# A change to a kernel

A Trainium2 kernel in raw Bass. Each change is traced through the code before it is run; then its result is given, and at the end why.

## The inputs

From the reference program:

~~~python
D_MODEL = 1024
BATCH = 1
SEQ = 256
DEPTH = 1
HEAD_DIM = 64
H_SB = 6
H_MOBA = 5
H_DSA = 5
W_SB = H_SB * HEAD_DIM
W_MOBA = H_MOBA * HEAD_DIM
W_DSA = H_DSA * HEAD_DIM
MOBA_BLOCK = 256
MOBA_TOPK = 3
MOBA_Q_CHUNK = 64
DSA_TOPK_MAX = 256
IDX_HEADS = 8
IDX_DIM = 64
Q_BLOCK = 128
D_FF = -(-8 * D_MODEL // (3 * 256)) * 256
N_BRANCH = 3
D_IN = 3 * W_SB + 3 * W_MOBA + 3 * W_DSA + IDX_HEADS * IDX_DIM + IDX_DIM + IDX_HEADS + N_BRANCH * D_MODEL
RMS_EPS = 1e-6
NEG_BIG = -1e30
ALIBI_HEADS = H_MOBA + H_DSA
kernel_name = "hybrid_sb_moba_dsa_adaln_sandwich"
_drawn_inputs = setup_inputs
def setup_inputs(seed: int = 0) -> dict:
    key = jax.random.key(seed)
    ks = jax.random.split(key, 16)
    nrm = lambda k, shape, s: jax.random.normal(k, shape, jnp.float32) * s
    L, D = DEPTH, D_MODEL
    return {
        "x": nrm(ks[0], (BATCH, SEQ, D), 1.0),
        "c": nrm(ks[1], (BATCH, D), 1.0),
        "w_ada": nrm(ks[2], (L, D, 6 * D), 0.5 * D ** -0.5),
        "b_ada": nrm(ks[3], (L, 6 * D), 0.01),
        "g_pre_mix": 1.0 + nrm(ks[4], (L, D), 0.02),
        "g_post_mix": 1.0 + nrm(ks[5], (L, D), 0.02),
        "w_in": nrm(ks[6], (L, D, D_IN), D ** -0.5),
        "b_gate": nrm(ks[7], (L, N_BRANCH * D), 0.01),
        "w_proj_sb": nrm(ks[8], (L, W_SB, D), W_SB ** -0.5),
        "w_proj_moba": nrm(ks[9], (L, W_MOBA, D), W_MOBA ** -0.5),
        "w_proj_dsa": nrm(ks[10], (L, W_DSA, D), W_DSA ** -0.5),
        "w_o": nrm(ks[11], (L, D, D), D ** -0.5),
        "g_pre_ffn": 1.0 + nrm(ks[12], (L, D), 0.02),
        "g_post_ffn": 1.0 + nrm(ks[13], (L, D), 0.02),
        "w_up": nrm(ks[14], (L, D, 2 * D_FF), D ** -0.5),
        "w_down": nrm(ks[15], (L, D_FF, D), D_FF ** -0.5),
    }
def setup_inputs(seed=0):
    import zlib
    import numpy as np
    out = dict(_drawn_inputs(seed))
    spreads = {}
    factors = {'b_ada': 2.875,
     'g_pre_mix': 2.873,
     'g_post_mix': 8.0,
     'b_gate': 21.505,
     'g_pre_ffn': 22.579,
     'g_post_ffn': 33.176}
    for name, (base, spread) in spreads.items():
        noise = np.random.default_rng([zlib.crc32(name.encode()), seed]).standard_normal(out[name].shape)
        drawn = base * np.exp(spread * noise) if base else spread * noise
        out[name] = __import__('jax').numpy.asarray(drawn.astype(out[name].dtype))
    for name, factor in factors.items():
        out[name] = (out[name] * factor).astype(out[name].dtype)
    return out
~~~

## The kernel

This version passes the check below. Parts that the changes do not touch are left out, as marked.

~~~python
from contextlib import ExitStack
import concourse.bass as bass
from concourse import mybir
F32 = mybir.dt.float32
F32R = mybir.dt.float32r
ALU = mybir.AluOpType
ACT = mybir.ActivationFunctionType
AX_X = mybir.AxisListType.X
P = 128
D = 1024
KC = D // P
S = 256
TT = S // P
HD = 64
H_SB, H_MB, H_DS, H_IX = 6, 5, 5, 8
# ... lines 16 to 19 left out
SCALE = HD ** -0.5
MASKED = -1e30
TAKEN = -3e38
SLOPES = [2.0 ** (-8.0 * (i + 1) / (H_MB + H_DS)) for i in range(H_MB + H_DS)]
CAUSAL = 3 * P
BANK = 512
# ... lines 26 to 28 left out
T_QIX, T_KIX, T_QMB, T_KMB, T_QSB, T_KSB, T_QDS, T_KDS, T_END = 0, 4, 5, 8, 11, 14, 17, 20, 23
V_MB, V_SB, V_DS = 0, W_MB, W_MB + W_SB
GATE_BLOCKS = 3 * D // BANK
MIX_BLOCKS = [(O_KIX, HD + H_IX), (O_QIX, W_IX), (O_QMB, W_MB), (O_KMB, W_MB), (O_VMB, W_MB),
# ... lines 33 to 35 left out
PROJ_COLS = 256
N_PROJ = D // PROJ_COLS
B_PROJ = N_MIX
B_WO = B_PROJ + N_PROJ
B_FFN = B_WO + 2
# ... lines 41 to 44 left out
    def features(b, tile, cols, base=0):
# ... lines 46 to 64 left out
UNITS = mix_units()
N_UNITS = len(UNITS)
# ... lines 67 to 92 left out
SOFT_NO = {n: i for i, n in enumerate(n for n in range(N_HEADS) if HEADS[n][0] != "sb")}
SB_NO = {n: i for i, n in enumerate(n for n in range(N_HEADS) if HEADS[n][0] == "sb")}
# ... lines 95 to 97 left out
    return sum(1 for m in SB_NO if m < n)
def pieces_at():
    plan = {}
    for b in range(N_MIX):
        us = [n for n, u in enumerate(UNITS) if u[0] == b]
        for q in range(4):
# ... lines 104 to 113 stand in the diff
EARLY_GATES = SIGMOID_FROM - FIRST_GATE
# ... lines 115 to 124 stand in the diff
LOADS = {b: 1 for b in range(B_FFN)}
LOADS.update({b: 5 for b in range(B_PROJ, B_WO)})
def raw_arrivals():
    count, out = [0, 0], []
    for r, (kind, b, _) in enumerate(RAW):
        count[r % 2] += 16 * (1 if kind == "ada" else LOADS[b])
        out.append(count[r % 2])
# ... lines 132 to 138 stand in the diff
    with ctx:
        def sb(name, shape, dt=F32, scope=ctx):
            return scope.enter_context(nc.sbuf_tensor(name, shape, dt))
        def sem(name):
            return ctx.enter_context(nc.semaphore(name))
        raw = [sb(f"raw{i}", [P, KC * BANK]) for i in range(2)]
        whi = [sb(f"whi{i}", [P, KC * BANK], F32R) for i in range(2)]
        wlo = [sb(f"wlo{i}", [P, KC * BANK], F32R) for i in range(2)]
        xt = sb("xt", [P, TT, D])
        hhi = sb("hhi", [P, KC, S], F32R)
# ... lines 149 to 154 stand in the diff
        crep = sb("crep", [P, KC, 32])
        ccol = sb("ccol", [P, KC])
        csil = sb("csil", [P, KC])
        col = [sb(f"col{g}", [P, 16]) for g in range(3)]
        ssq = sb("ssq", [P, 8, 2])
        var, root_, rinv = (sb(name, [P, 8]) for name in ("var", "root", "rinv"))
        warm = sb("warm", [P, 1])
        mrow = sb("mrow", [P, 2, BANK])
        select = sb("select", [P, 4, P])
        mix = ExitStack()
        v = sb("v", [P, TT, D], scope=mix)
        qk = sb("qk", [P, 3 * KC, S], scope=mix)
# ... lines 167 to 190 left out
        ada_end = [sb(f"ada_end{i}", [P, KC * BANK], scope=start) for i in range(2)]
# ... lines 192 to 197 left out
        fsil = [sb(f"fsil{i}", [P, 2, S], scope=ffn) for i in range(2)]
        fhi = [sb(f"fhi{i}", [P, 2, S], F32R, scope=ffn) for i in range(2)]
        flo = [sb(f"flo{i}", [P, 2, S], F32R, scope=ffn) for i in range(2)]
        ffn.close()
        psum = ctx.enter_context(nc.psum_tensor("psum", [P, 8, BANK], F32))
        bank = [psum[:, i, :] for i in range(8)]
# ... lines 204 to 211 stand in the diff
        x_in, c_in, rows_in, stored = sem("x_in"), sem("c_in"), sem("rows_in"), sem("stored")
        rows_set, consts = sem("rows_set"), sem("consts")
        w_hi, w_lo = sem("w_hi"), sem("w_lo")
        units = sem("units")
        unit_read = sem("unit_read")
        gemv = sem("gemv")
        c_ready = sem("c_ready")
        act_step, dve_step = sem("act_step"), sem("dve_step")
        ss_ready, var_ready, sqrt_ready, xn_ready = sem("ss_ready"), sem("var_ready"), sem("sqrt_ready"), sem("xn_ready")
        x_turned, h_act, h_dve, h_hi, h_lo = sem("x_turned"), sem("h_act"), sem("h_dve"), sem("h_hi"), sem("h_lo")
        wix_turned, wix_ready, dve_scaled = sem("wix_turned"), sem("wix_ready"), sem("dve_scaled")
        m_ready, m_turned, col_ready, m_spread, gb_ready = (sem("m_ready"), sem("m_turned"), sem("col_ready"),
                                                           sem("m_spread"), sem("gb_ready"))
        bg_in, bg_turned, bg_ready = sem("bg_in"), sem("bg_turned"), sem("bg_ready")
        logits, relu_ready, score_added, score_masked, sel_ready = (sem("logits"), sem("relu_ready"),
                                                                   sem("score_added"), sem("score_masked"), sem("sel_ready"))
        z_ready, y_ready, max_ready, exp_ready, p_ready = sem("z_ready"), sem("y_ready"), sem("max_ready"), sem("exp_ready"), sem("p_ready")
        p_turned, pt_ready = sem("p_turned"), sem("pt_ready")
        ln_ready, sp_ready, sp_masked, sums, a_ready, a_masked = (sem("ln_ready"), sem("sp_ready"), sem("sp_masked"),
                                                                 sem("sums"), sem("a_ready"), sem("a_masked"))
        o_ready, o_hi, o_lo = sem("o_ready"), sem("o_hi"), sem("o_lo")
        sig_ready, gated, merged, m_hi, m_lo = sem("sig_ready"), sem("gated"), sem("merged"), sem("m_hi"), sem("m_lo")
        x_new = sem("x_new")
        up_done, down_done, silu_done, f_ready, f_hi, f_lo = (sem("up_done"), sem("down_done"), sem("silu_done"),
                                                             sem("f_ready"), sem("f_hi"), sem("f_lo"))
        d_hi, d_lo, up_hi, up_lo = sem("d_hi"), sem("d_lo"), sem("up_hi"), sem("up_lo")
        block = ctx.enter_context(nc.Block())
        x_dram = x.rearrange("b (t p) d -> p (b t) d", p=P)
        out_dram = out.rearrange("b (t p) d -> p (b t) d", p=P)
        ada_dram = w_ada.rearrange("l (p k) n -> p (l k) n", k=KC)
        in_dram = w_in.rearrange("l (k p) n -> p (l k) n", p=P)
# ... lines 243 to 248 stand in the diff
                return buf[:, 0:KC * n].rearrange("p (k n) -> p k n", n=n)
            if b < B_WO:
                return buf[:, 0:N_OCH * PROJ_COLS].rearrange("p (k n) -> p k n", n=PROJ_COLS)
            if b < B_FFN:
                return buf[:, :].rearrange("p (k n) -> p k n", n=D)
            return buf[:, :].rearrange("p (k n) -> p k n", n=BANK)
        def block_parts(b):
            if b < N_MIX or b >= B_FFN:
# ... lines 257 to 262 left out
        @block.sync
        def _(sp):
            sp.dma_start(ccol[:, :], c.rearrange("b (p k) -> p (b k)", k=KC)).then_inc(c_in, 16)
            for t in range(TT):
                sp.dma_start(xt[:, t, :], x_dram[:, t, :]).then_inc(x_in, 16)
            def load(r):
                kind, b, u = RAW[r]
                dst, arrived = raw[r % 2], raw_in[r % 2]
# ... lines 271 to 277 stand in the diff
                if kind == "ada":
                    sp.dma_start(dst[:, :].rearrange("p (k n) -> p k n", k=2),
                                 ada_dram[:, 2 * u:2 * u + 2, 4 * BANK * b:4 * BANK * (b + 1)]).then_inc(arrived, 16)
                elif b < N_MIX:
                    c0, n = MIX_BLOCKS[b]
                    sp.dma_start(block_view(dst, b), in_dram[:, :, c0:c0 + n]).then_inc(arrived, 16)
                elif b < B_WO:
                    c0 = PROJ_COLS * (b - B_PROJ)
                    view = block_view(dst, b)
                    cols = slice(c0, c0 + PROJ_COLS)
                    for w, k0, n, last in ((w_proj_sb, 0, 3, None), (w_proj_moba, 3, 2, 7), (w_proj_dsa, 5, 2, 8)):
                        sp.dma_start(view[:, k0:k0 + n, :],
                                     w[0, 0:n * P, cols].rearrange("(k p) n -> p k n", p=P)).then_inc(arrived, 16)
                        if last is not None:
                            sp.dma_start(view[0:HD, last, :], w[0, n * P:n * P + HD, cols]).then_inc(arrived, 16)
                else:
                    k0 = 4 * (b - B_WO)
                    sp.dma_start(block_view(dst, b), wo_dram[:, k0:k0 + 4, :]).then_inc(arrived, 16)
            def load_rows(g):
                if g == 0:
                    sp.wait_ge(rows_set, 2)
                else:
                    sp.wait_ge(m_ready, g)
                sp.dma_start(brow[0:P:32, :], b_ada[0, 4 * BANK * g:4 * BANK * (g + 1)].rearrange("(j n) -> j n", n=BANK)).then_inc(rows_in, 16)
                for w, j in GAIN_ROWS[g]:
                    sp.dma_start(grow[32 * j:32 * j + 33:32, :], w.rearrange("l (j n) -> (l j) n", j=2)).then_inc(rows_in, 16)
            GAIN_ROWS = [[(g_pre_mix, 2)], [(g_post_mix, 0)], [(g_pre_ffn, 0), (g_post_ffn, 2)]]
            sp.dma_start(bgr[:, :], b_gate.rearrange("l (k p) -> (l k) p", p=P)).then_inc(bg_in, 16)
# ... lines 306 to 318 stand in the diff
                    sp.wait_ge(w_hi, 4 * (B_WO + 1 + i))
                    sp.wait_ge(w_lo, 4 * (B_WO + 1 + i))
                else:
                    sp.wait_ge(up_hi, 4 * (i - 1))
                    sp.wait_ge(up_lo, 4 * (i - 1))
                for a in range(2):
                    sp.dma_start(view[:, :, a, :], up_dram[:, :, bass.ds(i * FSTEP + FF * a, FSTEP)]).then_inc(raw_in[slot], 16)
                if first:
                    sp.wait_ge(units, BLOCK_DONE[B_WO - 1])
                    sp.wait_ge(merged, KC)
                else:
                    sp.wait_ge(d_hi, i - 1)
                    sp.wait_ge(d_lo, i - 1)
                sp.dma_start(draw[slot][:, :, :], down_dram[:, bass.ds(2 * i, 2), :]).then_inc(down_in[slot], 16)
# ... lines 333 to 345 left out
        def _(pool):
# ... lines 347 to 354 left out
            pool.affine_select(out=ident[:, :], in_=ident[:, :], compare_op=ALU.not_equal, fill=1.0,
                               base=0, pattern=[[-1, P]], channel_multiplier=1).then_inc(consts, 1)
            pool.affine_select(out=tri[:, :], in_=tri[:, :], compare_op=ALU.is_ge, fill=0.0,
                               base=0, pattern=[[-1, P]], channel_multiplier=1).then_inc(consts, 1)
            pool.tensor_copy(dist[:, :], bufa[0][:, :].bitcast(mybir.dt.int32)).then_inc(consts, 1)
            pool.wait_ge(consts, 8)
            for c0 in (0, 2 * P):
                pool.affine_select(out=dist[:, c0:c0 + P], in_=dist[:, c0:c0 + P], compare_op=ALU.is_ge, fill=MASKED,
                                   base=0, pattern=[[-1, P]], channel_multiplier=1).then_inc(consts, 1)
            for u in range(N_UNITS):
                if u == LOGITS_LAST:
                    pool.wait_ge(score_added, TT * H_IX)
                    for c0 in (0, 2 * P):
                        pool.affine_select(out=score[:, c0:c0 + P], in_=score[:, c0:c0 + P], compare_op=ALU.is_ge, fill=MASKED,
                                           base=0, pattern=[[-1, P]], channel_multiplier=1).then_inc(score_masked, 1)
                if u in SECOND_AT and SECOND_AT[u] in SB_NO:
# ... lines 371 to 373 left out
                    for c0 in (0, 2 * P):
                        pool.affine_select(out=buft[n % 2][:, c0:c0 + P], in_=buft[n % 2][:, c0:c0 + P], compare_op=ALU.is_gt, fill=0.0,
                                           base=0, pattern=[[1, P]], channel_multiplier=-1).then_inc(a_masked, 1)
                if u in EXP_AT and EXP_AT[u] in SB_NO:
# ... lines 378 to 380 left out
                    for c0 in (0, 2 * P):
                        pool.affine_select(out=bufp[n % 2][:, c0:c0 + P], in_=bufp[n % 2][:, c0:c0 + P], compare_op=ALU.is_gt, fill=0.0,
                                           base=0, pattern=[[1, P]], channel_multiplier=-1).then_inc(sp_masked, 1)
# ... lines 384 to 391 left out
        def _(act):
# ... lines 393 to 397 left out
            def cut_hi(b, q):
                if q == 0:
                    r = RAW_OF_BLOCK[b]
                    act.wait_ge(raw_in[r % 2], RAW_ARRIVED[r])
# ... lines 402 to 405 left out
                act.activation(block_view(whi[b % 2], b)[0:p, k0:k1, :], block_view(raw[r % 2], b)[0:p, k0:k1, :],
                               ACT.Copy).then_inc(w_hi, 1)
            def square_sum(j, n, src, squares):
                act.activation(squares, src, ACT.Square, accum_out=ssq[:, j, n:n + 1]).then_inc(ss_ready, 1)
            def root(j):
                act.wait_ge(var_ready, j + 1)
# ... lines 412 to 427 stand in the diff
                    act.activation(hhi[:, 4 * half:4 * half + 4, tokens], hx[:, t, 4 * half:4 * half + 4, :],
                                   ACT.Copy).then_inc(h_hi, 1)
            def take_unit(u):
                b, what, c0, n, dest = UNITS[u]
                src = bank[B_UNIT + u % 2]
                act.wait_ge(units, u + 1)
                if what == "index keys and weights":
                    act.activation(qk[0:HD, dest, :], src[0:HD, 0:S], ACT.Copy)
                    act.activation(qk[HD:2 * HD, dest, :], src[0:HD, 0:S], ACT.Copy)
                    ins = act.activation(wixt[HD:n, :], src[HD:n, 0:S], ACT.Copy)
                elif what == "features":
                    scale = SCALE if T_QSB <= dest < T_KSB else 1.0
                    ins = act.activation(qk[0:n, dest, :], src[0:n, 0:S], ACT.Copy, scale=scale)
                elif what == "values":
                    ins = act.activation(v[:, dest[0], dest[1]:dest[1] + n], src[:, 0:n], ACT.Copy)
                else:
                    if u == FIRST_GATE:
                        act.wait_ge(bg_ready, 1)
                    ins = act.activation(gates[:, dest, :], src[:, 0:S], ACT.Sigmoid if u >= SIGMOID_FROM else ACT.Identity,
                                         bias=bgc[:, dest:dest + 1])
                ins.then_inc(unit_read, 1)
# ... lines 449 to 451 left out
            load_roots()
            act.wait_ge(x_in, 16 * TT)
            for t in range(TT):
                for n in range(2):
                    cols = slice(BANK * n, BANK * (n + 1))
# ... lines 457 to 471 stand in the diff
                    if h >= 2:
                        act.wait_ge(score_added, TT * (h - 1))
                    act.activation(bufp[h % 2][:, :], bank[B_Z + h % 3][:, 0:CAUSAL], ACT.Relu).then_inc(relu_ready, 1)
                if u in EXP_AT and EXP_AT[u] in SOFT_NO:
                    n = EXP_AT[u]
# ... lines 477 to 483 left out
                    for t, (c0, c1) in enumerate(((0, P), (P, CAUSAL))):
                        ins = act.activation(bufp[n % 2][:, c0:c1], bufa[n % 2][:, c0:c1], ACT.Exp,
                                             scale=SLOPES[2 * h + (branch == "ds")],
                                             bias=smax[:, n % 2, t:t + 1], accum_out=ssum[:, n % 2, t:t + 1])
# ... lines 488 to 551 left out
            def norm_y(k, t):
                j = 2 + 2 * t if k == 0 else 6 + t
                for n in range(2):
# ... lines 555 to 558 left out
                    square_sum(j, n, bank[B_Y[k][t] + n][:, :], squares[n])
                root(j)
            def norm_new_x(t):
                for n in range(2):
                    act.wait_ge(x_new, 2 * t + n + 1)
                    square_sum(3 + 2 * t, n, xt[:, t, BANK * n:BANK * (n + 1)], squares[n])
                root(3 + 2 * t)
            squares = [f[:, :, :].rearrange("p j n -> p (j n)") for f in fsil]
            for q in range(4):
                cut_up_hi(0, 1, q, True)
# ... lines 569 to 577 stand in the diff
                act.activation(fsil[slot][:, j, :], bank[2 * (1 - slot) + j][:, 0:S], ACT.Silu).then_inc(silu_done, 1)
            def f_part(i, slot, j):
                act.wait_ge(f_ready, 2 * i + j + 1)
                act.activation(fhi[slot][:, j, :], fsil[slot][:, j, :], ACT.Copy).then_inc(f_hi, 1)
            def step(i, slot, first, last):
                if not last:
# ... lines 584 to 604 left out
        def _(dve):
# ... lines 606 to 610 left out
            def cut_lo(b, q):
# ... lines 612 to 614 left out
                dve.tensor_tensor(block_view(wlo[b % 2], b)[0:p, k0:k1, :], block_view(raw[r % 2], b)[0:p, k0:k1, :],
                                  block_view(whi[b % 2], b)[0:p, k0:k1, :].bitcast(F32), ALU.subtract).then_inc(w_lo, 1)
            def inverse_root(j, meanwhile=lambda: None):
                v, r, t = var[:, j:j + 1], rinv[:, j:j + 1], root_[:, j:j + 1]
                dve.wait_ge(ss_ready, 2 * j + 1)
                then(dve.tensor_scalar(v, ssq[:, j, 0:1], 1.0 / D, EPS, ALU.mult, ALU.add))
                dve.wait_ge(ss_ready, 2 * j + 2)
                dve.scalar_tensor_tensor(v, ssq[:, j, 1:2], 1.0 / D, v, ALU.mult, ALU.add).then_inc(var_ready, 1)
                meanwhile()
                dve.wait_ge(sqrt_ready, j + 1)
                then(dve.reciprocal(r, t))
                then(dve.tensor_scalar(t, v, r, r, ALU.mult, ALU.mult))
                then(dve.tensor_scalar(t, t, -0.5, 1.5, ALU.mult, ALU.add))
# ... lines 628 to 649 stand in the diff
                lo, hi = mrow[0:HD, g % 2, :], mrow[HD:P, g % 2, :]
                if g == 0:
                    ins = dve.scalar_tensor_tensor(hi, hi, 1.0, grow[HD:P, :], ALU.add, ALU.mult)
                elif g == 1:
                    ins = dve.tensor_tensor(lo, lo, grow[0:HD, :], ALU.mult)
                else:
                    dve.scalar_tensor_tensor(lo, lo, 1.0, grow[0:HD, :], ALU.add, ALU.mult)
                    ins = dve.tensor_tensor(hi, hi, grow[HD:P, :], ALU.mult)
                then(ins)
                dve.sem_inc(m_ready, 1)
            def columns(g):
                dve.wait_ge(m_turned, g + 1)
                then(dve.tensor_copy(col[g][:, :].rearrange("p (j c) -> p j c", j=4),
                                     bank[B_ROWS[g]][:, :].rearrange("p (c j r) -> p j c r", c=4, j=4)[:, :, :, 0]))
                dve.sem_inc(col_ready, 1)
            then(dve.memset(select[:, :, :], 0.0))
            for j in range(4):
                ins = dve.memset(select[32 * j:32 * j + 1, j, :], 1.0)
            then(ins)
            dve.wait_ge(c_ready, 1)
            dve.tensor_copy(crep[:, :, :], csil[:, :, None].to_broadcast([P, KC, 32])).then_inc(c_ready, 1)
            for t in range(TT):
                inverse_root(t)
            dve.wait_ge(consts, 7)
            for t in range(TT):
# ... lines 675 to 686 stand in the diff
                for b, q in PIECES_AT.get(u, []):
                    cut_lo(b, q)
                if u == 3:
                    dve.wait_ge(wix_turned, 1)
                    then(dve.tensor_copy(wix[:, :, :], bank[B_ADA][:, 0:TT * H_IX].rearrange("p (t h) -> p t h", t=TT)))
                    dve.sem_inc(wix_ready, 1)
                if u in LOGITS_AT:
                    h = LOGITS_AT[u]
                    dve.wait_ge(relu_ready, h + 1)
                    if h:
                        dve.wait_ge(score_added, TT * h)
                    for t, (c0, c1) in enumerate(((0, P), (P, CAUSAL))):
                        w = wix[:, t, h:h + 1]
                        if h == 0:
                            ins = dve.tensor_scalar(score[:, c0:c1], bufp[0][:, c0:c1], w, 0.0, ALU.mult, ALU.add)
                        else:
                            ins = dve.scalar_tensor_tensor(score[:, c0:c1], bufp[h % 2][:, c0:c1], w, score[:, c0:c1],
# ... lines 704 to 711 left out
                if u in NORM_AT and NORM_AT[u] in SOFT_NO:
# ... lines 713 to 716 left out
                    for t, (c0, c1) in enumerate(((0, P), (P, CAUSAL))):
                        ins = dve.tensor_scalar(bufp[n % 2][:, c0:c1], bufp[n % 2][:, c0:c1], ssum[:, n % 2, t:t + 1], None, ALU.mult)
# ... lines 719 to 730 left out
                if u in SCORES_AT and SCORES_AT[u] in SOFT_NO:
# ... lines 732 to 740 left out
                    for t, (c0, c1) in enumerate(((0, P), (P, CAUSAL))):
                        ins = dve.reduce_max(smax[:, n % 2, t:t + 1], bufa[n % 2][:, c0:c1], AX_X)
                    then(ins)
                    dve.tensor_scalar(smax[:, n % 2, :], smax[:, n % 2, :], -slope, None, ALU.mult).then_inc(max_ready, 1)
                if u in ROUND_AT:
# ... lines 746 to 750 left out
                    for t, c0, c1 in halves:
                        ins = dve.max(top8[:, t, :], src[:, c0:c1])
                    then(ins)
                    for t, c0, c1 in halves:
                        ins = dve.match_replace(work[:, c0:c1], top8[:, t, :], src[:, c0:c1], TAKEN)
# ... lines 756 to 787 left out
            def add_residual(k, t):
                j = 2 + 2 * t if k == 0 else 6 + t
                halves = [slice(BANK * n, BANK * (n + 1)) for n in range(2)]
                def gain(n):
                    dve.wait_ge(ss_ready, 2 * j + n + 1)
                    ins = dve.tensor_tensor(xn[:, t, halves[n]], bank[B_Y[k][t] + n][:, :], gb[k + 1][:, halves[n]], ALU.mult)
# ... lines 794 to 798 left out
                for n in range(2):
                    dve.wait_ge(dve_scaled, 2 * (2 * k + t) + n + 1)
                    dve.scalar_tensor_tensor(xt[:, t, halves[n]], xn[:, t, halves[n]], rinv[:, j:j + 1], xt[:, t, halves[n]],
                                             ALU.mult, ALU.add).then_inc(x_new, 1)
            def cut_up_lo(i, slot, q):
                dve.wait_ge(up_hi, 4 * i + q + 1)
                dve.tensor_tensor(block_view(wlo[slot], B_FFN)[:, 2 * q:2 * q + 2, :], block_view(raw[slot], B_FFN)[:, 2 * q:2 * q + 2, :],
                                  block_view(whi[slot], B_FFN)[:, 2 * q:2 * q + 2, :].bitcast(F32), ALU.subtract).then_inc(up_lo, 1)
            def cut_down_lo(i, slot):
                dve.wait_ge(d_hi, i + 1)
                dve.tensor_tensor(dlo[slot][:, :, :], draw[slot][:, :, :], dhi[slot][:, :, :].bitcast(F32), ALU.subtract).then_inc(d_lo, 1)
            for q in range(4):
                cut_up_lo(0, 1, q)
# ... lines 812 to 821 stand in the diff
                dve.tensor_tensor(fsil[slot][:, j, :], bank[2 * (1 - slot) + j][:, S:2 * S], fsil[slot][:, j, :], ALU.mult).then_inc(f_ready, 1)
            def f_rest(i, slot, j):
                dve.wait_ge(f_hi, 2 * i + j + 1)
                dve.tensor_tensor(flo[slot][:, j, :], fsil[slot][:, j, :], fhi[slot][:, j, :].bitcast(F32), ALU.subtract).then_inc(f_lo, 1)
            def step(i, slot, last):
# ... lines 827 to 844 left out
            for t in range(TT):
                add_residual(1, t)
        @block.tensor
        def _(pe):
            def three(dst, a, b, first, last):
# ... lines 850 to 874 stand in the diff
                    mm = pe.transpose(bank[B_ROWS[g]][:, P * n:P * (n + 1)], mrow[:, g % 2, P * n:P * (n + 1)], ident[:, :])
                mm.then_inc(m_turned, 1)
            def spread_rows(g):
                if g == 1:
                    pe.wait_ge(o_lo, N_HEADS)
                else:
                    pe.wait_ge(gb_ready, 2)
                for n in range(2):
                    j = n if g == 1 else 2 + n
                    pe.matmul(bank[6 + n][:, :], select[:, j, :], mrow[:, g % 2, :], start=True, stop=True).then_inc(m_spread, 1)
# ... lines 885 to 893 stand in the diff
                if u >= 2:
                    pe.wait_ge(unit_read, u - 1)
                w = [block_view(x[b % 2], b)[:, :, c0:c0 + n] for x in (whi, wlo)]
                for k in range(KC):
# ... lines 898 to 906 stand in the diff
                    else:
                        t = dest[0]
                        mm = three(bank[B_UNIT + u % 2][:, 0:n], [x[:, k, P * t:P * (t + 1)] for x in (hhi, hlo)],
                                   [x[:, k, :] for x in w], k == 0, k == KC - 1)
                mm.then_inc(units, 1)
            def query_major(dst, q, k, p0):
                pe.matmul(dst[:, 0:P], q[p0:p0 + HD, 0:P], k[p0:p0 + HD, 0:P], start=True, stop=True)
                return pe.matmul(dst[:, P:CAUSAL], q[p0:p0 + HD, P:S], k[p0:p0 + HD, :], start=True, stop=True)
            def key_major(dst, q, k, p0):
                pe.matmul(dst[:, 0:S], k[p0:p0 + HD, 0:P], q[p0:p0 + HD, :], start=True, stop=False, skip_group_check=True)
                return pe.matmul(dst[:, S:CAUSAL], k[p0:p0 + HD, P:S], q[p0:p0 + HD, P:S], start=False, stop=True,
# ... lines 918 to 928 left out
            def second(n):
# ... lines 930 to 935 left out
                else:
# ... lines 937 to 940 left out
                    for c in range(3):
                        mm = pe.transpose(bank[B_T][:, P * c:P * (c + 1)], bufp[n % 2][:, P * TURNED[c]:P * (TURNED[c] + 1)], ident[:, :])
                    mm.then_inc(p_turned, 1)
            def output(n):
# ... lines 945 to 952 left out
                dst, cols = bank[B_O + n % 2][p0:p0 + HD, :], slice(v0 + HD * h, v0 + HD * (h + 1))
                pe.matmul(dst[:, 0:S], v[:, 0, cols], a[:, 0:S], start=True, stop=False, skip_group_check=True)
                pe.matmul(dst[:, P:S], v[:, 1, cols], a[:, S:CAUSAL], start=False, stop=True, skip_group_check=True).then_inc(o_ready, 1)
            pe.wait_ge(consts, 7)
            for t in range(TT):
                turn_x(0, t)
# ... lines 959 to 966 stand in the diff
                if u == 2:
                    pe.wait_ge(unit_read, 1)
                    pe.wait_ge(m_ready, 1)
                    for t in range(TT):
                        mm = pe.transpose(bank[B_ADA][:, H_IX * t:H_IX * (t + 1)], wixt[HD:HD + H_IX, P * t:P * (t + 1)],
# ... lines 972 to 978 stand in the diff
                    h = LOGITS_AT[u]
                    if h == 0:
                        pe.wait_ge(unit_read, 5)
                        pe.wait_ge(bg_ready, 1)
                    if h >= 3:
                        pe.wait_ge(relu_ready, h - 2)
                    query_major(bank[B_Z + h % 3], qk[:, T_QIX + h // 2, :], qk[:, T_KIX, :], HD * (h % 2)).then_inc(logits, 1)
# ... lines 986 to 991 left out
            for f in range(KC):
                b = B_PROJ + f // 2
                if f % 2 == 0:
                    pe.wait_ge(w_hi, 4 * (b + 1))
                    pe.wait_ge(w_lo, 4 * (b + 1))
                if f == 0:
                    pe.wait_ge(o_hi, N_HEADS)
# ... lines 999 to 1004 stand in the diff
                for i, branch in enumerate(("sb", "mb", "ds")):
                    for c, ch in enumerate(BRANCH_CHUNKS[branch]):
                        rows_ = P if ch < FULL_OCH else HD
                        mm = three(bank[2 * i + f % 2][:, 0:S], [x[0:rows_, ch, :] for x in w],
                                   [ohi[0:rows_, ch, :], olo[0:rows_, ch, :]], c == 0, c == 2)
                mm.then_inc(units, 1)
                if f in SPREAD_AT:
                    spread_rows(SPREAD_AT[f])
            def out_part(t, half, n, kk):
                b, k = B_WO + half, 4 * half + kk
                return three(bank[B_Y[0][t] + n][:, :], [x[:, k, P * t:P * (t + 1)] for x in (hhi, hlo)],
                             [block_view(x[b % 2], b)[:, kk, BANK * n:BANK * (n + 1)] for x in (whi, wlo)],
                             k == 0, k == KC - 1)
            pe.wait_ge(gb_ready, 4)
            for t in range(TT):
                if t == 1:
                    pe.wait_ge(gated, 3 * KC)
                for kk in range(4):
# ... lines 1023 to 1026 left out
                    for n in range(2):
                        mm = out_part(t, 0, n, kk)
# ... lines 1029 to 1032 left out
            for t in range(TT):
                for n in range(2):
                    for kk in range(4):
                        mm = out_part(t, 1, n, kk)
# ... lines 1037 to 1039 left out
            def up_tile(i, slot, j, first):
                dst = bank[2 * (1 - slot) + j]
                for a in range(2):
                    for k in range(KC):
# ... lines 1044 to 1046 left out
                        mm = three(dst[:, S * a:S * (a + 1)], w, [hhi[:, k, :], hlo[:, k, :]], k == 0, k == KC - 1)
# ... lines 1048 to 1055 left out
            def down_part(i, slot, t, n, first, last):
                for j in range(2):
                    mm = three(bank[B_Y[1][t] + n][:, :], [x[:, j, P * t:P * (t + 1)] for x in (fhi[slot], flo[slot])],
# ... lines 1059 to 1088 left out
TURNED = (0, 1, 2)
# ... lines 1090 to 1092 left out
def kernel(**inputs):
# ... lines 1094 to 1099 left out
    for name in _INS:
        a = _np.ascontiguousarray(inputs[name])
        arrays[f"in_{name}_dram"] = a
        args.append(nc.dram_tensor(f"in_{name}_dram", a.shape, _mybir.dt.from_np(a.dtype), kind="ExternalInput").ap())
    for i, (shape, dtype) in enumerate(_OUTS):
        dt = _mybir.dt.from_np(_np.dtype(dtype))
        args.append(nc.dram_tensor(f"out_{i}_dram", shape, dt, kind="ExternalOutput").ap())
# ... lines 1107 to 1109 left out
~~~

## The check

Each version is built for the chip and then run in the instruction-level simulator with its race detector on. The run must end, and the outputs must be finite and agree with the reference within bounds. A version can fail by a data race, a semaphore race, a deadlock, NaN or inf, wrong values, a read of memory that it has not written, or a refusal by the build. The simulator fills memory that was never written with NaN and refuses most reads of bytes that still belong to an earlier tile.

## Change 1, to the kernel above

~~~diff
--- before.py
+++ after.py
@@ -104,10 +104,16 @@
             plan.setdefault(us[q * len(us) // 4], []).append((b + 1, q))
     return plan
 PIECES_AT = pieces_at()
-ADA_AFTER = dict(zip((2, 4, 6, 8, 10, 11, 13, 15), ((g, u) for g in (1, 2) for u in range(4))))
+ADA_PARTS = 2 * KC
+ADA_USE = [5 + 3 * n for n in range(KC)]
+ADA_USE += [31 + (N_UNITS - 4 - 31) * n // (KC - 1) for n in range(KC)]
+ADA_AT = {u: n for n, u in enumerate(ADA_USE)}
+ADA_LOAD_AT = {1: 0}
+ADA_LOAD_AT.update({u + 1: n + 1 for n, u in enumerate(ADA_USE[:-1])})
+GEMV_DONE = [4, 4 + KC, 4 + 2 * KC]
+ROWS_AT = {ADA_USE[g * KC - 1] + 1: g for g in (1, 2)}
 SPREAD_AT = {1: 1, 3: 2}
-ADA_AT = {min(n for n, x in enumerate(UNITS) if x[0] == b): gu for b, gu in ADA_AFTER.items()}
-ROWS_AT = {u + 1: g for u, (g, part) in ADA_AT.items() if part == 3}
+ROWS_LOAD_AFTER = {2: 1, 13: 2}
 TURN_AT = {u + 1: g for u, g in ROWS_AT.items()}
 COLUMNS_AT = {u + 1: g for u, g in TURN_AT.items()}
 SIGMOID_FROM = max(EXP_AT) + 4
@@ -115,10 +121,7 @@
 SIGMOID_BATCHES = 3
 def raw_uses():
     uses = [("ada", 0, u) for u in range(2)]
-    for b in range(B_FFN):
-        uses.append(("block", b, 0))
-        if b in ADA_AFTER:
-            uses.append(("ada", *ADA_AFTER[b]))
+    uses += [("block", b, 0) for b in range(B_FFN)]
     return uses
 RAW = raw_uses()
 N_RAW = len(RAW)
@@ -132,7 +135,6 @@
     return out, count
 RAW_ARRIVED, RAW_COUNT = raw_arrivals()
 RAW_OF_BLOCK = {b: r for r, (kind, b, _) in enumerate(RAW) if kind == "block"}
-RAW_OF_ADA = {(g, u): r for r, (kind, g, u) in enumerate(RAW) if kind == "ada"}
 def decoder_layer(nc, x, c, w_ada, b_ada, g_pre_mix, g_post_mix, w_in, b_gate, w_proj_sb,
                   w_proj_moba, w_proj_dsa, w_o, g_pre_ffn, g_post_ffn, w_up, w_down, out):
     ctx = ExitStack()
@@ -149,6 +151,7 @@
         hlo = sb("hlo", [P, KC, S], F32R)
         xn = sb("xn", [P, TT, D])
         hx = xn[:, :, :].rearrange("p t (k n) -> p t k n", n=P)
+        ada_part = xn[:, :, :].rearrange("p t n -> p (t n)")
         diag = [xn[:, t, D - P:D] for t in range(TT)]
         h32 = xn[:, :, :].rearrange("p t (k n) -> p (t k) n", n=S)
         ident = sb("ident", [P, P])
@@ -204,8 +207,9 @@
         B_UNIT, B_Z, B_T, B_ADA, B_O = 0, 2, 4, 5, 6
         B_ROWS = (7, B_ADA, B_ADA)
         B_Y = ((6, 0), (4, 6))
-        B_TURNED = ((0, 2), (2, 4))
-        ada_in = [sem(f"ada_in{i}") for i in range(2)]
+        B_TURNED = (2, 4)
+        ada_in = [sem(f"ada_in{k}") for k in range(KC // 2, KC)]
+        part_in = sem("part_in")
         raw_in = [sem(f"raw_in{i}") for i in range(2)]
         down_in = [sem(f"down_in{i}") for i in range(2)]
         pool_step = sem("pool_step")
@@ -243,6 +247,8 @@
         up_dram = w_up.rearrange("l (k p) n -> p (l k) n", p=P)
         down_dram = w_down.rearrange("l (k p) n -> p (l k) n", p=P)
         wo_dram = w_o.rearrange("l (k p) n -> p (l k) n", p=P)
+        def turned(c):
+            return bank[c // 2][:, S * (c % 2):S * (c % 2 + 1)]
         def block_view(buf, b):
             if b < N_MIX:
                 n = MIX_BLOCKS[b][1]
@@ -271,7 +277,7 @@
                 if r >= 2:
                     before, b0, u0 = RAW[r - 2]
                     if before == "ada":
-                        sp.wait_ge(gemv, 4 * b0 + u0 + 1)
+                        sp.wait_ge(gemv, u0 + 1)
                     else:
                         sp.wait_ge(w_hi, 4 * (b0 + 1))
                         sp.wait_ge(w_lo, 4 * (b0 + 1))
@@ -306,13 +312,14 @@
             load(0)
             load(1)
             for i in range(2):
-                sp.dma_start(ada_end[i][:, :].rearrange("p (k n) -> p k n", k=2),
-                             ada_dram[:, 4 + 2 * i:6 + 2 * i, 0:4 * BANK]).then_inc(ada_in[i], 16)
+                for kk in range(2):
+                    k = 4 + 2 * i + kk
+                    sp.dma_start(ada_end[i][:, 4 * BANK * kk:4 * BANK * (kk + 1)], ada_dram[:, k, 0:4 * BANK]).then_inc(ada_in[2 * i + kk], 16)
             load_rows(0)
             for r in range(2, N_RAW):
                 load(r)
-                if RAW[r][0] == "ada" and RAW[r][2] == 1:
-                    load_rows(RAW[r][1])
+                if RAW[r][1] in ROWS_LOAD_AFTER:
+                    load_rows(ROWS_LOAD_AFTER[RAW[r][1]])
             def load_step(i, slot, first):
                 view = block_view(raw[slot], B_FFN).rearrange("p k (a n) -> p k a n", a=2)
                 if first:
@@ -412,16 +419,14 @@
                 act.activation(root_[:, j:j + 1], var[:, j:j + 1], ACT.Sqrt).then_inc(sqrt_ready, 1)
             def load_roots():
                 act.activation(warm[:, :], crep[:, 0, 0:1], ACT.Sqrt, scale=0.0, bias=1.0)
-            def modulate(k, t):
-                shift, gain = (col[0][:, 0:8], col[0][:, 8:16]) if k == 0 else (col[1][:, 8:16], col[2][:, 0:8])
-                base = B_TURNED[k][t]
-                j = 2 * k + t
+            def modulate(t):
+                j = TT + t
                 act.wait_ge(x_turned, 2 * j + 1)
-                act.wait_ge(col_ready, 1 if k == 0 else 3)
+                act.wait_ge(col_ready, 3)
                 tokens = slice(P * t, P * (t + 1))
                 for c in range(4):
-                    ins = act.activation(hx[:, t, c, :], bank[base][:, P * c:P * (c + 1)], ACT.Identity,
-                                         bias=shift[:, c:c + 1], scale=gain[:, c:c + 1])
+                    ins = act.activation(hx[:, t, c, :], bank[B_TURNED[t]][:, P * c:P * (c + 1)], ACT.Identity,
+                                         bias=col[1][:, 8 + c:9 + c], scale=col[2][:, c:c + 1])
                 ins.then_inc(h_act, 1)
                 for half, ready in enumerate((h_act, h_dve)):
                     act.wait_ge(ready, j + 1)
@@ -457,15 +462,30 @@
                     square_sum(t, n, xt[:, t, cols], xn[:, t, cols])
             for t in range(TT):
                 root(t)
+            act.preload_act_table_set("natural_log_exp_and_others")
             for q in range(4):
                 cut_hi(0, q)
-            for t in range(TT):
-                modulate(0, t)
-            act.preload_act_table_set("natural_log_exp_and_others")
+            act.wait_ge(x_turned, 2 * TT)
+            act.wait_ge(col_ready, 1)
+            for pair in range(4):
+                if pair % 2 == 0:
+                    for c in (2 * pair, 2 * pair + 1):
+                        ins = act.activation(h32[:, c, :], turned(c), ACT.Identity, bias=col[0][:, c:c + 1],
+                                             scale=col[0][:, 8 + c:9 + c])
+                    ins.then_inc(h_act, 1)
+                act.wait_ge(h_dve if pair % 2 else h_act, pair // 2 + 1)
+                act.activation(hhi[:, 2 * pair:2 * pair + 2, :], h32[:, 2 * pair:2 * pair + 2, :], ACT.Copy).then_inc(h_hi, 1)
             for u in range(N_UNITS):
                 for b, q in PIECES_AT.get(u, []):
                     cut_hi(b, q)
                 take_unit(u)
+                if u in ADA_LOAD_AT:
+                    n = ADA_LOAD_AT[u]
+                    if n == 0:
+                        act.wait_ge(h_lo, 4)
+                    else:
+                        act.wait_ge(gemv, 4 + n)
+                    act.dma_start(ada_part, ada_dram[:, n % KC, 4 * BANK * (1 + n // KC):4 * BANK * (2 + n // KC)]).then_inc(part_in, 16)
                 if u in LOGITS_AT:
                     h = LOGITS_AT[u]
                     act.wait_ge(logits, h + 1)
@@ -569,9 +589,9 @@
             norm_y(0, 0)
             norm_new_x(0)
             norm_y(0, 1)
-            modulate(1, 0)
+            modulate(0)
             norm_new_x(1)
-            modulate(1, 1)
+            modulate(1)
             cut_down_hi(0, 1, True)
             def silu_tile(i, slot, j):
                 act.wait_ge(up_done, 2 * i + j + 1)
@@ -628,22 +648,20 @@
                 then(dve.tensor_scalar(r, r, t, None, ALU.mult))
             def spread_root(j, t):
                 dve.tensor_scalar(diag[t], ident[:, :], rinv[:, j:j + 1], None, ALU.mult).then_inc(xn_ready, 1)
-            def modulate(k, t):
-                shift, gain = (col[0][:, 0:8], col[0][:, 8:16]) if k == 0 else (col[1][:, 8:16], col[2][:, 0:8])
-                base = B_TURNED[k][t]
-                j = 2 * k + t
+            def modulate(t):
+                j = TT + t
                 dve.wait_ge(x_turned, 2 * j + 2)
                 tokens = slice(P * t, P * (t + 1))
                 for c in range(4, 8):
-                    ins = dve.tensor_scalar(hx[:, t, c, :], bank[base + 1][:, P * (c - 4):P * (c - 3)], gain[:, c:c + 1],
-                                            shift[:, c:c + 1], ALU.mult, ALU.add)
+                    ins = dve.tensor_scalar(hx[:, t, c, :], bank[B_TURNED[t] + 1][:, P * (c - 4):P * (c - 3)], col[2][:, c:c + 1],
+                                            col[1][:, 8 + c:9 + c], ALU.mult, ALU.add)
                 ins.then_inc(h_dve, 1)
                 for half in range(2):
                     dve.wait_ge(h_hi, 2 * j + half + 1)
                     dve.tensor_tensor(hlo[:, 4 * half:4 * half + 4, tokens], hx[:, t, 4 * half:4 * half + 4, :],
                                       hhi[:, 4 * half:4 * half + 4, tokens].bitcast(F32), ALU.subtract).then_inc(h_lo, 1)
             def rows(g):
-                dve.wait_ge(gemv, 4 * (g + 1))
+                dve.wait_ge(gemv, GEMV_DONE[g])
                 dve.wait_ge(rows_in, (32, 64, 112)[g])
                 m = mrow[:, g % 2, :]
                 then(dve.tensor_tensor(m, bank[B_ADA][:, :], brow[:, :], ALU.add))
@@ -675,12 +693,20 @@
                 spread_root(t, t)
             dve.wait_ge(bg_turned, 1)
             dve.tensor_copy(bgc[:, :], bank[4][:, 0:3 * KC]).then_inc(bg_ready, 1)
+            rows(0)
             for q in range(4):
                 cut_lo(0, q)
-            rows(0)
             columns(0)
-            for t in range(TT):
-                modulate(0, t)
+            dve.wait_ge(x_turned, 2 * TT)
+            for pair in range(4):
+                if pair % 2 == 0:
+                    for c in (2 * pair + 2, 2 * pair + 3):
+                        ins = dve.tensor_scalar(h32[:, c, :], turned(c), col[0][:, 8 + c:9 + c], col[0][:, c:c + 1],
+                                                ALU.mult, ALU.add)
+                    ins.then_inc(h_dve, 1)
+                dve.wait_ge(h_hi, pair + 1)
+                dve.tensor_tensor(hlo[:, 2 * pair:2 * pair + 2, :], h32[:, 2 * pair:2 * pair + 2, :],
+                                  hhi[:, 2 * pair:2 * pair + 2, :].bitcast(F32), ALU.subtract).then_inc(h_lo, 1)
             def reach(n):
                 return dsel if HEADS[n][0] == "ds" else dist
             for u in range(N_UNITS):
@@ -812,10 +838,10 @@
             for t in range(TT):
                 add_residual(0, t)
                 if t:
-                    modulate(1, t - 1)
+                    modulate(t - 1)
                 inverse_root(3 + 2 * t)
                 spread_root(3 + 2 * t, t)
-            modulate(1, TT - 1)
+            modulate(TT - 1)
             cut_down_lo(0, 1)
             def f_tile(i, slot, j):
                 dve.wait_ge(silu_done, 2 * i + j + 1)
@@ -850,25 +876,28 @@
                 pe.matmul(dst, a[0], b[0], start=first, stop=False)
                 pe.matmul(dst, a[0], b[1], start=False, stop=False)
                 return pe.matmul(dst, a[1], b[0], start=False, stop=last)
-            def products(g, u):
-                if u == 0 and g:
+            def product(k, w):
+                for j in range(4):
+                    mm = pe.matmul(bank[B_ADA][32 * j:32 * j + 32, :], crep[:, k, :], w[:, BANK * j:BANK * (j + 1)],
+                                   start=k == 0, stop=k == KC - 1, tile_position=(0, 32 * j))
+                return mm
+            def first_products():
+                for u in range(4):
+                    if u < 2:
+                        pe.wait_ge(raw_in[u], RAW_ARRIVED[u])
+                    for kk in range(2):
+                        if u >= 2:
+                            pe.wait_ge(ada_in[2 * (u - 2) + kk], 16)
+                        buf = raw[u] if u < 2 else ada_end[u - 2]
+                        mm = product(2 * u + kk, buf[:, 4 * BANK * kk:4 * BANK * (kk + 1)])
+                    mm.then_inc(gemv, 1)
+            def later_product(n):
+                if n == 0:
                     pe.wait_ge(wix_ready, 1)
-                    if g == 2:
-                        pe.wait_ge(col_ready, g)
-                if g == 0 and u >= 2:
-                    pe.wait_ge(ada_in[u - 2], 16)
-                    buf = ada_end[u - 2]
-                else:
-                    r = RAW_OF_ADA[(g, u)]
-                    pe.wait_ge(raw_in[r % 2], RAW_ARRIVED[r])
-                    buf = raw[r % 2]
-                w = buf[:, :].rearrange("p (k n) -> p k n", k=2)
-                for kk in range(2):
-                    k = 2 * u + kk
-                    for j in range(4):
-                        mm = pe.matmul(bank[B_ADA][32 * j:32 * j + 32, :], crep[:, k, :], w[:, kk, BANK * j:BANK * (j + 1)],
-                                       start=k == 0, stop=k == KC - 1, tile_position=(0, 32 * j))
-                mm.then_inc(gemv, 1)
+                elif n == KC:
+                    pe.wait_ge(col_ready, 2)
+                pe.wait_ge(part_in, 16 * (n + 1))
+                product(n % KC, ada_part).then_inc(gemv, 1)
             def turn_rows(g):
                 pe.wait_ge(m_ready, g + 1)
                 for n in range(4):
@@ -885,9 +914,12 @@
             def turn_x(k, t):
                 pe.wait_ge(xn_ready, 2 * k + t + 1)
                 for half in range(2):
-                    for c in range(4):
-                        c0 = P * (4 * half + c)
-                        mm = pe.matmul(bank[B_TURNED[k][t] + half][:, P * c:P * (c + 1)], xt[:, t, c0:c0 + P], diag[t], start=True, stop=True)
+                    for c in range(4 * half, 4 * half + 4):
+                        if k == 0:
+                            dst = turned(c)[:, P * t:P * (t + 1)]
+                        else:
+                            dst = bank[B_TURNED[t] + half][:, P * (c % 4):P * (c % 4 + 1)]
+                        mm = pe.matmul(dst, xt[:, t, P * c:P * (c + 1)], diag[t], start=True, stop=True)
                     mm.then_inc(x_turned, 1)
             def unit(u):
                 b, what, c0, n, dest = UNITS[u]
@@ -898,9 +930,9 @@
                     if k % 2 == 0 and (u == 0 or UNITS[u - 1][0] != b):
                         pe.wait_ge(w_hi, 4 * b + k // 2 + 1)
                         pe.wait_ge(w_lo, 4 * b + k // 2 + 1)
-                    if u == 0 and k % 4 == 0:
-                        pe.wait_ge(h_hi, 2 + k // 4 + 1)
-                        pe.wait_ge(h_lo, 2 + k // 4 + 1)
+                    if u == 0 and k % 2 == 0:
+                        pe.wait_ge(h_hi, k // 2 + 1)
+                        pe.wait_ge(h_lo, k // 2 + 1)
                     if what != "values":
                         mm = three(bank[B_UNIT + u % 2][0:n, 0:S], [x[:, k, :] for x in w], [hhi[:, k, :], hlo[:, k, :]],
                                    k == 0, k == KC - 1)
@@ -959,8 +991,7 @@
             pe.wait_ge(bg_in, 16)
             pe.transpose(bank[4][:, 0:3 * KC], bgr[:, :], ident[0:3 * KC, 0:3 * KC]).then_inc(bg_turned, 1)
             pe.wait_ge(c_ready, 2)
-            for u in range(4):
-                products(0, u)
+            first_products()
             turn_rows(0)
             for u in range(N_UNITS):
                 unit(u)
@@ -972,7 +1003,7 @@
                                           ident[HD:HD + H_IX, HD:HD + H_IX])
                     mm.then_inc(wix_turned, 1)
                 if u in ADA_AT:
-                    products(*ADA_AT[u])
+                    later_product(ADA_AT[u])
                 if u in TURN_AT:
                     turn_rows(TURN_AT[u])
                 if u in LOGITS_AT:
@@ -999,6 +1030,7 @@
                     pe.wait_ge(o_lo, N_HEADS)
                 if f < 2:
                     pe.wait_ge(unit_read, N_UNITS)
+                    pe.wait_ge(col_ready, 3)
                 else:
                     pe.wait_ge(gated, 3 * (f - 1))
                 w = [block_view(x[b % 2], b)[:, :, P * (f % 2):P * (f % 2 + 1)] for x in (whi, wlo)]
~~~

### Trace

1. The diff, in order.
- Constants: `ADA_AFTER` becomes `ADA_USE`, `ADA_AT`, `ADA_LOAD_AT`, `GEMV_DONE`; `ROWS_AT` is derived anew and `ROWS_LOAD_AFTER` added.
- `raw_uses`: later "ada" loads leave the raw ring; `RAW_OF_ADA` goes.
- `ada_part`: a [P, 2048] view of `xn`. `B_TURNED` is (2, 4); `ada_in` has four semaphores; `part_in` is new; `turned(c)` is half of bank c//2.
- SP: the gemv wait is `u0 + 1`, `ada_end` takes four DMAs, row loads follow blocks 2 and 13.
- ACT: `modulate(t)` serves the second norm only; the first norm works by pairs in `h32`; weight DMAs are issued in the unit loop.
- DVE: `rows(0)` precedes `cut_lo(0, q)`; pair loop; `GEMV_DONE`.
- PE: `product`, `first_products`, `later_product`; `turn_x` addresses; unit 0 waits; `col_ready` 3 before the projections.

2. Unit numbers. Features are 23 units (T_END), values 3 branches x 2 tiles = 6, gates 3072/128 = 24, so N_UNITS would be 53; the body of `mix_units` is left out. Then ADA_USE is 5, 8, ..., 26, and 31 + 18n//7 = 31, 33, 36, 38, 41, 43, 46, 49. All differ. ROWS_AT = {27: 1, 50: 2}, TURN_AT = {28, 51}, COLUMNS_AT = {29, 52}. Does the last fall outside the loop? The largest index is 52, and the formula gives N_UNITS-4+3 = N_UNITS-1 for any count, so columns(2) always runs.

3. Raw ring. RAW is ada0, ada1, then block b at r = b + 2. Does the FFN hand-over still meet the right slot? Eight entries were removed, an even number, and all lay before B_WO (the last old one followed block 15). Block B_WO therefore keeps its slot, and `load_step`'s waits on `w_hi` and `w_lo` at `4 * (B_WO + 1 + i)` keep their meaning. For r = 2 and 3 the wait is gemv 1 and 2, the reads of raw0 and raw1. From r = 4 block b waits for the cuts of block b-2. Sound.

4. First gemv. Part u covers k = 2u, 2u+1; for u = 2, kk = 1 the code waits `ada_in[1]`, filled with k = 5 at columns 2048:4096 of `ada_end[0]`, the slice `product` reads. u = 3 takes `ada_in[2]` and `[3]`, k = 6 and 7. start at k = 0 and stop at k = 7, each j in its own quadrant. gemv ends at 4 = GEMV_DONE[0].

5. Does `rows(0)` ahead of `cut_lo(0, q)` close a cycle? It needs gemv 4 and rows_in 32. SP issues `load_rows(0)` before load(2). PE reaches `first_products` after `turn_x`, the `b_gate` transpose and `c_ready` 2, all supplied by DVE or ACT earlier. Nothing there needs `w_lo`. No cycle.

6. Turned x. turn_x(0, t) writes chunk c at bank c//2, columns 256(c%2)+128t: the four banks 0 to 3 fully covered, each matmul start and stop. x_turned reaches 4, and ACT and DVE both wait 2*TT = 4 before reading or overwriting `diag` inside `xn`. ACT reads c = 0, 1 (bank 0), then 4, 5 (bank 2); DVE reads 2, 3 (bank 1), then 6, 7 (bank 3). Two readers never share a bank.

7. Pair loop. Pair 0: ACT waits h_act 1 and copies h32 0:2, h_hi = 1. Pair 1: waits h_dve 1. Pair 2: h_act 2. Pair 3: h_dve 2, h_hi = 4. DVE's subtraction for pair p waits h_hi p+1, which follows whichever engine wrote h32. h_lo ends at 4. The totals h_act 2, h_dve 2, h_hi 4, h_lo 4 are what modulate(t) expects with j = 2: it waits x_turned 5, h_act 3, h_hi 5. ACT waits `col_ready` 1; DVE's own `columns` goes through `then`. The operands col[0][:, c] as shift and [:, 8+c] as gain match the old slices.

8. Could unit 0 write bank 0 while ACT still reads it? At k = 0 PE waits h_hi 1, whose copy waited h_act 1, incremented after c = 0, 1 were read. At k = 2, 4, 6 it waits 2, 3, 4, the pairs that hold those chunks. Unit 1 uses bank 1 only after all four. Closed.

9. `ada_part`. Load 0 is issued on ACT at u = 1 after `act.wait_ge(h_lo, 4)`. The last readers of `xn` are DVE's subtractions (counted by h_lo), ACT's copies (before h_hi, which DVE awaited) and PE's diag reads (before x_turned). Load n >= 1 waits gemv 4 + n: products 0 to n-1 have finished. Product n waits part_in 16(n+1). Only one load is ever in flight, so part_in cannot be filled by two DMAs, the hazard that the Trainium skill's DMA page names for a shared semaphore. Shapes: 2048 columns in `xn`, in the DRAM slice and in four BANK slices; the last slice is columns 4096:6144 of 6144.

10. Deadlock between ACT and PE? Load 1 is at u = 6, product 1 at u = 8. The tight case is load 9 at ACT u = 32 and product 9 at PE u = 33: ACT's take_unit(32) needs units 33, which PE signals at unit 32; its gemv wait needs product 8, at PE u = 31. The last is load 15 at 47, product at 49. Some attention waits of ACT's iteration 31 are left out; a wait there on PE's attention work at u = 33 would close a cycle, but no printed line shows one (logits at u waits PE's work at the same u).

11. SP at block 13 waits m_ready 2, from DVE rows(1) at u = 27. That needs gemv 12 (product 7 at u = 26) and rows_in 64 (after block 2). Blocks 11, 12 and 13 are already issued; if the gates come last, with four units per block, block 14 is needed first around u = 37. No cycle. rows_in ends at 32 + 32 + 48 = 112.

12. Bank 5. wix is transposed there at u = 2 after m_ready 1; product 0 waits wix_ready. Rows(1) waits gemv 12, turning waits m_ready 2, product 8 waits col_ready 2, after columns(1) has read the bank. Projection f = 1 writes bank 2*2+1 = 5 while columns(2) is now as late as u = 52; the added `pe.wait_ge(col_ready, 3)` at f < 2 orders it. spread_rows reads mrow after that same wait, and rows(2) writes mrow[0], whose reader was turn_rows(0), already awaited.

13. End of `ada_part`'s life. The later writes of `xn` or `h32` begin with the merge and add_residual. Both follow projection matmuls, which PE starts after product 15 and after col_ready 3, itself after gemv 20. The ordering holds. The `start` scope under `ada_end` is overlaid by buffers whose first unit writes follow unit 0, hence col_ready 1 and gemv 4; its exact neighbours are left out.

14. Second norm: banks 2, 3 for t = 0 and 4, 5 for t = 1, as before, with the same columns of col[1] and col[2]. The table preload moves earlier but stays after the Sqrt roots; Identity and Copy are the filler functions that the Trainium skill's ScalarE page puts in every set. No SBUF is added.

15. No fault was met. The riskiest new access is the DMA into `ada_part` over `xn`; `act.wait_ge(h_lo, 4)` closes its start and `act.wait_ge(gemv, 4 + n)` each reuse. The remaining doubt is an unseen use of `xn` or an unseen attention wait during the units. The forecast is a pass.

Verdict before the run: it passes the check (chance of passing: 83 in 100).

### Result

The version passed the check.

## Why change 1 passed

A near version failed with a semaphore race:

~~~text
SemaphoreRace: PE (I-1952) waits for semaphore $100 ada_in0 >= 16, which can be met by SP (I-58) (incremented it to 16) and also by SP (I-59) (incremented it to 32): on hardware the wait may pass after either.
~~~

From that version to this one:

~~~diff
--- before.py
+++ after.py
@@ -209,5 +209,5 @@
         B_Y = ((6, 0), (4, 6))
         B_TURNED = (2, 4)
-        ada_in = [sem(f"ada_in{i}") for i in range(2)]
+        ada_in = [sem(f"ada_in{k}") for k in range(KC // 2, KC)]
         part_in = sem("part_in")
         raw_in = [sem(f"raw_in{i}") for i in range(2)]
@@ -315,5 +315,5 @@
                 for kk in range(2):
                     k = 4 + 2 * i + kk
-                    sp.dma_start(ada_end[i][:, 4 * BANK * kk:4 * BANK * (kk + 1)], ada_dram[:, k, 0:4 * BANK]).then_inc(ada_in[i], 16)
+                    sp.dma_start(ada_end[i][:, 4 * BANK * kk:4 * BANK * (kk + 1)], ada_dram[:, k, 0:4 * BANK]).then_inc(ada_in[2 * i + kk], 16)
             load_rows(0)
             for r in range(2, N_RAW):
@@ -888,5 +888,5 @@
                     for kk in range(2):
                         if u >= 2:
-                            pe.wait_ge(ada_in[u - 2], 16 * (kk + 1))
+                            pe.wait_ge(ada_in[2 * (u - 2) + kk], 16)
                         buf = raw[u] if u < 2 else ada_end[u - 2]
                         mm = product(2 * u + kk, buf[:, 4 * BANK * kk:4 * BANK * (kk + 1)])
@@ -1031,4 +1031,5 @@
                 if f < 2:
                     pe.wait_ge(unit_read, N_UNITS)
+                    pe.wait_ge(col_ready, 3)
                 else:
                     pe.wait_ge(gated, 3 * (f - 1))
~~~

The easiest place to break was the first gemv's tail. Before the change, one DMA filled each `ada_end` buffer and raised its own `ada_in[i]` once. Now two DMAs fill each buffer, and SP waits for nothing between them.

The near version gave both DMAs `ada_in[i]` and waited `16 * (kk + 1)`. Its message names that pair: PE's wait for `ada_in0 >= 16` can be met by I-58 (to 16) or I-59 (to 32). The Trainium skill's DMA page agrees: with two DMAs in flight on one semaphore, the later one's early engine completions can fill the count before the earlier one has landed.

The passing version has four semaphores, `range(KC // 2, KC)`. SP raises `ada_in[2 * i + kk]` once, and PE waits `ada_in[2 * (u - 2) + kk], 16` before the product for k = 4, 5, 6 or 7. Each wait can be met by one DMA only. The diff also adds `pe.wait_ge(col_ready, 3)` before the projections; the message does not concern that line, which orders bank 5 as step 12 says.

The new `part_in` is shared by sixteen DMAs and still holds. From n = 1 on, load n is issued after `act.wait_ge(gemv, 4 + n)`, so product n-1 has finished, and that product waited `part_in` 16n. One load is in flight at a time. The same wait keeps `ada_part` from being overwritten while PE reads it.

The simulator pass does not prove a chip run; none was made.

The trace in hindsight. The forecast was right. Step 4 decided it by matching each `ada_in` wait to its slice, though it did not say why two DMAs could not share a semaphore there; step 9 gave that reason for `part_in` only.

Step 5 is false in "all supplied by DVE or ACT earlier": the `b_gate` transpose waits `pe.wait_ge(bg_in, 16)`, which SP raises. SP issues that DMA before `load(0)`, so no cycle follows. Step 10 names one tight case where there are three: loads 11 and 13, at ACT u = 37 and 42 with products at PE u = 38 and 43, leave the same gap as load 9.

Steps 2, 10, 11 and 13 rested partly on left-out lines: the unit list, attention waits, gate order, and scope neighbours. The pass settles, for the simulator, that no unseen attention wait closed a cycle and no unseen use of `xn` raced.

To carry over. When one DMA is split so that its consumer can start on the first part, give each part its own semaphore, or keep the next part from being issued until the previous one has raised the semaphore in full.
